# A change to a kernel

A Trainium2 kernel in Tile. Each change is traced through the code before it is run; then its result is given, and at the end why.

## The inputs

From the reference program:

~~~python
D_MODEL = 1024
BATCH = 1
SEQ = 1024
DEPTH = 1
CHUNK = 64
SGU_BLOCK = 128
SGU_WIDTH = D_MODEL
SGU_GROUPS = 8
SGU_GROUP_DIM = SGU_WIDTH // SGU_GROUPS
RWKV_HEAD = 64
RWKV_WIDTH = D_MODEL
RWKV_HEADS = RWKV_WIDTH // RWKV_HEAD
DECAY_LORA = max(32, int(round(1.8 * D_MODEL ** 0.5 / 32)) * 32)
ICLR_LORA = max(32, int(round(1.8 * D_MODEL ** 0.5 / 32)) * 32)
GATE_LORA = max(32, int(round(0.6 * D_MODEL ** 0.8 / 32)) * 32)
D_FF = int(round(8 * D_MODEL / 3 / 128)) * 128
CONV_WIDTH = 3
LN_EPS = 1e-5
GN_EPS = 64e-5
ALPHA = (2.0 * DEPTH) ** 0.25
BETA = (8.0 * DEPTH) ** -0.25
SHIFT_W = 3 * RWKV_WIDTH + DECAY_LORA + ICLR_LORA + GATE_LORA
IN_COLS = 2 * SGU_WIDTH + SHIFT_W + 2 * D_MODEL
IN_SPLITS = [SGU_WIDTH, 2 * SGU_WIDTH, 2 * SGU_WIDTH + SHIFT_W]
RWKV_SPLITS = [RWKV_WIDTH, 2 * RWKV_WIDTH, 3 * RWKV_WIDTH, 3 * RWKV_WIDTH + DECAY_LORA,
               3 * RWKV_WIDTH + DECAY_LORA + ICLR_LORA]
_first_inputs = setup_inputs
~~~

The reference program's inputs, by name, type and shape:

~~~text
x: float32 [1, 1024, 1024]
ln_in_g: float32 [1024]
ln_in_b: float32 [1024]
w_in: float32 [1, 1024, 7456]
b_gate: float32 [1, 2048]
mu_shift: float32 [1, 3360]
sgu_ln_g: float32 [1, 1024]
sgu_ln_b: float32 [1, 1024]
w_s: float32 [1, 8, 128, 128]
b_s: float32 [1, 8, 128]
w0: float32 [1, 1024]
w2: float32 [1, 64, 1024]
a0: float32 [1, 1024]
a2: float32 [1, 64, 1024]
g2: float32 [1, 160, 1024]
k_k: float32 [1, 1024]
k_a: float32 [1, 1024]
r_k: float32 [1, 16, 64]
lnx_g: float32 [1, 1024]
lnx_b: float32 [1, 1024]
w_o: float32 [1, 1024, 1024]
ln1_g: float32 [1, 1024]
ln1_b: float32 [1, 1024]
w_up: float32 [1, 1024, 5376]
conv_w: float32 [1, 3, 2688]
conv_b: float32 [1, 2688]
w_down: float32 [1, 2688, 1024]
ln2_g: float32 [1, 1024]
ln2_b: float32 [1, 1024]
~~~

## The kernel

This version passes the check below. Parts that the changes do not touch are left out, as marked.

~~~python
from contextlib import ExitStack
import numpy as np
import concourse.bass as bass
from concourse import mybir
from concourse._compat import with_exitstack
from concourse.masks import make_identity
F32 = mybir.dt.float32
F32R = mybir.dt.float32r
AF = mybir.ActivationFunctionType
ALU = mybir.AluOpType
AX = mybir.AxisListType
P = 128
D = 1024
S = 1024
HT = 512
KT = 8
NCH = 8
NPAIR = 8
FF = 2688
NF = FF // P
GRP = 3
ALPHA = 2.0 ** 0.25
LN_EPS = 1e-5
GN_EPS = 64e-5
DECAY_C = float(np.exp(-0.5))
C_W0, C_A0, C_KK, C_KA, C_RK, C_LG, C_LB = (8 * i for i in range(7))
C_BGA, C_BGB, C_MUR, C_MUK, C_MUV = (56 + 8 * i for i in range(5))
C_MUL = 96
C_LNG, C_LNB, C_L1G, C_L1B = 99, 107, 115, 123
C_SLG, C_SLB = 131, 139
C_CW = 147
C_CB = C_CW + 3 * NF
NPAR = C_CB + NF
T_U, T_V, T_R, T_K, T_VAL, T_L, T_GA, T_GB = 0, 8, 16, 24, 32, 40, 43, 51
@with_exitstack
def hybrid_block(ctx: ExitStack, tc, x, w_in, pars, rows, bs, ws, lor, w_o, w_up, w_dn, out):
    nc = tc.nc
    V, A, G, T = nc.vector, nc.scalar, nc.gpsimd, nc.tensor
    const = ctx.enter_context(tc.tile_pool(name="const", bufs=1))
    dram = ctx.enter_context(tc.tile_pool(name="dram", bufs=1, space=bass.MemoryType.DRAM))
    tiny = ctx.enter_context(tc.tile_pool(name="tiny", bufs=4))
    xl_d = dram.tile([KT, P, D], F32, name="xl_d")
    v_d = dram.tile([KT, P, KT, P], F32, name="v_d")
    m_d = dram.tile([KT, P, S], F32, name="m_d")
    a_d = [dram.tile([64, 1040], F32, name=f"a_d{i}") for i in range(2)]
    y_d = [dram.tile([64, 1040], F32, name=f"y_d{i}") for i in range(2)]
    x_d = [dram.tile([64, 1040], F32, name=f"x_d{i}") for i in range(2)]
    ident = const.tile([P, P], F32, name="ident")
    make_identity(nc, ident)
    par = const.tile([P, NPAR], F32, name="par")
    nc.sync.dma_start(par, pars)
    omu = const.tile([P, 27], F32, name="omu")
    V.tensor_scalar(omu, par[:, C_MUR:C_MUR + 27], -1.0, 1.0, ALU.mult, ALU.add)
    oka = const.tile([P, 8], F32, name="oka")
    V.tensor_scalar(oka, par[:, C_KA:C_KA + 8], -0.5, 1.0, ALU.mult, ALU.add)
    hpar = const.tile([P, 40], F32, name="hpar")
    for i, b in enumerate((C_W0, C_A0, C_KA, C_BGA, C_BGB)):
        V.tensor_scalar(hpar[:, 8 * i:8 * i + 8], par[:, b:b + 8], 0.5, None, ALU.mult)
    eps_ln = const.tile([P, 1], F32, name="eps_ln")
    G.memset(eps_ln, LN_EPS)
    eps_gn = const.tile([P, 1], F32, name="eps_gn")
    G.memset(eps_gn, GN_EPS)
    tri = const.tile([P, P], F32, name="tri")
# ... lines 64 to 66 left out
    bones = const.tile([P, P], F32R, name="bones")
    V.tensor_copy(bones, tri)
    cm = const.tile([P, P], F32, name="cm")
    V.scalar_tensor_tensor(cm, tri, -1.0 / 64.0, ident, ALU.mult, ALU.add)
    ones = const.tile([P, P], F32, name="ones")
# ... lines 72 to 74 left out
        rs = slice(64 * q, 64 * q + 64)
        G.affine_select(out=tri[rs, 0:64], in_=tri[rs, 0:64], pattern=[[1, 64]], compare_op=ALU.is_gt,
                        fill=0.0, base=0, channel_multiplier=-1)
        G.affine_select(out=tri[rs, 64:128], in_=tri[rs, 64:128], pattern=[[1, 64]], compare_op=ALU.is_ge,
                        fill=0.0, base=0, channel_multiplier=-1)
    bmsk = const.tile([P, 64], F32, name="bmsk")
    G.memset(bmsk, 1.0)
    for q in range(2):
        rs = slice(64 * q, 64 * q + 64)
        G.affine_select(out=bmsk[rs].rearrange("p (b i) -> p b i", i=16), in_=bmsk[rs].rearrange("p (b i) -> p b i", i=16),
                        pattern=[[-16, 4], [0, 16]], compare_op=ALU.is_ge, fill=0.0, base=-16, channel_multiplier=1)
    smask = const.tile([P, P], F32, name="smask")
    G.memset(smask, 1.0)
    G.memset(smask.rearrange("p (c t) -> p c t", t=64)[:, :, 0:1], 0.0)
    def rstd_of(var, eps, scale=1.0, n=1, tag="rs"):
        s = tiny.tile([P, n], F32, name="rs_s", tag=tag + "s")
        A.activation(s, var, AF.Sqrt, bias=eps, scale=scale)
        r = tiny.tile([P, n], F32, name="rs_r", tag=tag + "r")
        V.reciprocal(r, s)
        return r
    def normalize(dst, src):
        st = tiny.tile([P, 2, 6], F32, name="ln_st")
        for q in range(2):
            V.bn_stats(st[:, q, :], src[:, q * HT:(q + 1) * HT])
        mv = tiny.tile([P, 2], F32, name="ln_mv")
        V.bn_aggr(mv, st)
        r = rstd_of(mv[:, 1:2], eps_ln)
        V.tensor_scalar(dst, src, mv[:, 0:1], r, ALU.subtract, ALU.mult)
    def layer_norm(dst, src, g_bc, b_bc):
        normalize(dst, src)
        V.tensor_tensor(dst, dst, g_bc, ALU.mult)
        G.tensor_tensor(dst, dst, b_bc, ALU.add)
    def split(hi, lo, raw, hi_eng="a", lo_eng="g"):
        if hi_eng == "a":
            A.copy(hi, raw)
        else:
            V.tensor_copy(hi, raw)
        (G if lo_eng == "g" else V).tensor_tensor(lo, raw, hi.bitcast(F32), ALU.subtract)
    def mm3(ps, lh, ll, rh, rl, first, last):
        T.matmul(ps, lh, rh, start=first, stop=False)
        T.matmul(ps, lh, rl, start=False, stop=False)
        T.matmul(ps, ll, rh, start=False, stop=last)
    def pool(name, bufs, space=None, side=None):
        kw = {} if space is None else {"space": space}
        return tc.tile_pool(name=name, bufs=bufs, side=side, reuse_waits="tile", **kw)
    PSUM = bass.MemoryType.PSUM
    st_w, st_s, st_t, st_m, st_l = (ExitStack() for _ in range(5))
    tpool = st_t.enter_context(pool("tpool", 1, side="right"))
    xh = [tpool.tile([P, KT, HT], F32R, name=f"xh{h}") for h in range(2)]
    xlo = [tpool.tile([P, KT, HT], F32R, name=f"xlo{h}") for h in range(2)]
    wp = st_w.enter_context(pool("wp", 2))
    sp = st_s.enter_context(pool("sp", 2))
    ps_m = st_m.enter_context(pool("ps_m", 2, PSUM))
    def load_w(t):
        wr = wp.tile([P, D], F32, name="wr", bufs=1)
        nc.sync.dma_start(wr, w_in[t])
        wh = wp.tile([P, D], F32R, name="wh")
        wl = wp.tile([P, D], F32R, name="wl")
        split(wh, wl, wr)
        return wh, wl
    def gemm(w, h, m=P):
        ps = ps_m.tile([P, HT], F32, name="ps")
        for k in range(KT):
            mm3(ps[0:m, :], w[0][:, k * P:k * P + m], w[1][:, k * P:k * P + m],
                xh[h][:, k, :], xlo[h][:, k, :], k == 0, k == KT - 1)
        return ps
    def shifted(pl, dst, ps, prev, mu, om, m=P):
        sh = pl.tile([P, HT + 1], F32, name="sh")
        if prev is None:
            G.memset(sh[0:m, 0:1], 0.0)
        else:
            G.tensor_copy(sh[0:m, 0:1], prev[0:m, :])
        A.mul(sh[0:m, 1:HT + 1], ps[0:m, :], mu[0:m])
        V.scalar_tensor_tensor(dst, ps[0:m, :], om[0:m], sh[0:m, 0:HT], ALU.mult, ALU.add)
        if prev is not None:
            return None
        cr = tiny.tile([P, 1], F32, name="shc")
        G.tensor_copy(cr[0:m, :], sh[0:m, HT:HT + 1])
        return cr
    lo_p = st_l.enter_context(pool("lora", 1))
    wst_w = lo_p.tile([P, S], F32R, name="wst_w")
    wst_a = lo_p.tile([P, S], F32R, name="wst_a")
    gd0 = lo_p.tile([P, S], F32, name="gd0")
    gd1 = lo_p.tile([96, S], F32R, name="gd1")
    wl_, prevs = [], [None] * 3
    def lora(i, h, ps):
        m = (P, P, 32)[i]
        hs = slice(h * HT, (h + 1) * HT)
        sl = gd0[:, hs] if i == 1 else aw.tile([m, HT], F32, name="gd")
# ... lines 164 to 171 left out
        lo = aw.tile([m, HT], F32, name="gdl")
        for rs, dst in parts:
            V.tensor_copy(dst[rs, hs], sl[rs])
            V.tensor_tensor(lo[rs], sl[rs], dst[rs, hs].bitcast(F32), ALU.subtract)
        mv_ = aw.tile([P, HT], F32, name="gdm")
# ... lines 177 to 186 left out
    with ExitStack() as st:
        aw = st.enter_context(pool("aw", 3))
        ps_t = st.enter_context(pool("ps_ta", 4, PSUM))
        def ln_norm(n):
            xt = aw.tile([P, D], F32, name="xt", bufs=6)
            nc.sync.dma_start(xt, x[n * P:(n + 1) * P, :])
            st_ = tiny.tile([P, 2, 6], F32, name="ln_st")
            for q in range(2):
                V.bn_stats(st_[:, q, :], xt[:, q * HT:(q + 1) * HT])
            mv = tiny.tile([P, 2], F32, name="ln_mv")
            V.bn_aggr(mv, st_)
            r = rstd_of(mv[:, 1:2], eps_ln)
            V.scalar_tensor_tensor(mv[:, 0:1], mv[:, 0:1], -1.0, r, ALU.mult, ALU.mult)
            A.activation(xt, xt, AF.Identity, bias=mv[:, 0:1], scale=r)
            nc.sync.dma_start(xl_d[n], xt)
            return xt
        def ln_spread(n, xt):
            h, off = n // 4, (n % 4) * P
            for q in range(2):
                pt = ps_t.tile([P, 4, P], F32, name="pt")
                xf = aw.tile([P, 4, P], F32, name="xf")
                for k in range(4):
                    kk = 4 * q + k
                    T.transpose(pt[:, k, :], xt[:, kk * P:(kk + 1) * P], ident)
                for k in range(4):
                    gk = par[:, C_LNG + 4 * q + k:C_LNG + 4 * q + k + 1]
                    bk_ = par[:, C_LNB + 4 * q + k:C_LNB + 4 * q + k + 1]
                    if q:
                        A.activation(xf[:, k, :], pt[:, k, :], AF.Identity, bias=bk_, scale=gk)
                    else:
                        V.tensor_scalar(xf[:, k, :], pt[:, k, :], gk, bk_, ALU.mult, ALU.add)
                dh = xh[h][:, 4 * q:4 * q + 4, off:off + P]
                V.tensor_copy(dh, xf)
                (G if q else V).tensor_tensor(xlo[h][:, 4 * q:4 * q + 4, off:off + P], xf, dh.bitcast(F32), ALU.subtract)
        SK = 2
# ... lines 222 to 234 left out
        zrow = aw.tile([64, 1040], F32, name="zrow", bufs=1)
# ... lines 236 to 239 left out
    with ExitStack() as st:
        ep = st.enter_context
# ... lines 242 to 244 left out
        sm = ep(pool("sm", 2))
        ps_p = ep(pool("ps_p", 3, PSUM))
        ps_c = ep(pool("ps_c", 2, PSUM))
        ps_y = ep(pool("ps_y", 1, PSUM))
        def ftile(tag="f", dt=F32):
            return fp.tile([P, HT], dt, name=tag, tag=tag, bufs={"f": 5, "ff": 2}[tag])
        def stile():
            return sp.tile([P, HT], F32, name="fs")
        vst = sp.tile([P, HT], F32, name="fv")[:, 0:6 * KT * KT].rearrange("p (n c s) -> p n c s", n=KT, c=KT)
        vmv = const.tile([P, KT, 2], F32, name="vmv")
        vrs = const.tile([P, KT], F32, name="vrs")
        gen = {}
        HD = (slice(0, 64), slice(64, 128))
        def c8(t):
            return t.rearrange("p (c t) -> p c t", t=64)
        def stage_g(p, nm):
            base, mc = {"k": (T_K, 1), "r": (T_R, 0), "v": (T_VAL, 2)}[nm]
            w = load_w(base + p)
            prev = None
            for h in range(2):
                ps = gemm(w, h)
                dst = b2p.tile([P, HT], F32, name="t_" + nm)
                prev = shifted(b1, dst, ps, prev, par[:, C_MUR + 8 * mc + p:C_MUR + 8 * mc + p + 1],
                               omu[:, 8 * mc + p:8 * mc + p + 1])
                gen[nm, p, h] = dst
            if nm == "v":
                raw = b1.tile([P, 3, P], F32, name="lraw")
                nc.sync.dma_start(raw, lor[p][:, 0:3, :])
                g0w = b2p.tile([P, P], F32, name="g0w")
                nc.sync.dma_start(g0w, lor[p][:, 3, :])
                wah = b1.tile([P, 2, P], F32R, name="wah")
                wal = b1.tile([P, P], F32R, name="wal")
                g1w = b2p.tile([96, P], F32R, name="g1w")
                V.tensor_copy(wah, raw[:, 0:2, :])
                for i in range(2):
                    V.tensor_tensor(wal[HD[i]], raw[HD[i], i, :], wah[HD[i], i, :].bitcast(F32), ALU.subtract)
                V.tensor_copy(g1w, raw[0:96, 2, :])
                V.tensor_tensor(g1w[64:96], raw[64:96, 2, :], g1w[64:96].bitcast(F32), ALU.subtract)
                gen["lw", p] = wah, wal, g0w, g1w
        def head_sum(ps, t):
            th, tl = ftile(dt=F32R), ftile(dt=F32R)
            A.copy(th, t)
            G.tensor_tensor(tl, t, th.bitcast(F32), ALU.subtract)
            T.matmul(ps, bones, th, start=True, stop=False)
            T.matmul(ps, bones, tl, start=False, stop=True)
        def stage_a(p, h):
# ... lines 291 to 296 left out
            pk = ps_p.tile([P, HT], F32, name="pp")
# ... lines 298 to 303 left out
            psw = ps_p.tile([P, HT], F32, name="pp")
            psa = ps_p.tile([P, HT], F32, name="pp")
# ... lines 306 to 316 left out
            gam = b2p.tile([P, NCH, 65], F32, name="gam")
# ... lines 318 to 321 left out
            ar = [b2p.tile([P, NCH, 2, 64], F32, name=f"ar{hd}") for hd in range(2)]
            bk = b1.tile([P, NCH, 2, 64], F32, name="bk")
# ... lines 324 to 335 left out
            nb = b2p.tile([P, NCH, 2, 64], F32, name="nb")
            for hd in range(2):
                rs = HD[hd]
                ot = HD[1 - hd]
                for q in range(2):
                    pg = ps_p.tile([P, 4, 2, 64], F32, name="pp")
# ... lines 342 to 352 left out
            bkt = b2p.tile([P, NCH, P], F32, name="bkt")
            for q in range(2):
                pb = ps_p.tile([P, 4, P], F32, name="pp")
# ... lines 356 to 358 left out
            sv = [b2p.tile([P, NCH, 64], F32, name=f"sv{hd}") for hd in range(2)]
            pv = ps_p.tile([P, NCH, 64], F32, name="pp")
# ... lines 361 to 369 left out
            psb = ps_p.tile([P, HT], F32, name="pp")
            head_sum(psb, bo)
            bv = b2p.tile([P, HT], F32, name="bv")
            V.tensor_tensor(bv, psb, v, ALU.mult)
            gen["u", p, h] = (ar, bkt, sv, nb, gam, bv)
        def stage_b(p, h):
            nb = gen["u", p, h][3]
            i = h
            da = b1.tile([64, 16, 16], F32, name="da")
            nc.sync.dma_start(da, a_d[i][:, 0:1024].rearrange("u (s t) -> u s t", t=64)[:, :, 0:16])
            yd = b1.tile([64, 16, 16], F32, name="yd")
            E = V
            E.tensor_copy(yd, da)
            E.memset(yd.rearrange("u s t -> u (s t)")[:, 0:256:17], 1.0)
            for s in range(1, 15):
                n = 15 - s
                tm = b1.tile([64, 64], F32, name="tm", bufs=2)
# ... lines 387 to 390 left out
            xd = b1.tile([64, 16, 16], F32, name="xd")
            E.tensor_copy(xd, yd.rearrange("u s t -> u t s"))
            y1 = b1.tile([P, NCH, 64], F32, name="iy")
            x1 = b1.tile([P, NCH, 64], F32, name="ix")
# ... lines 395 to 399 left out
            def prod(lhs, rhs):
                pr = ps_p.tile([P, NCH, 64], F32, name="pp")
                for c in range(NCH):
                    for rs in HD:
                        T.matmul(pr[rs, c, :], lhs[rs, c], rhs[rs, c], start=True, stop=True)
                return pr
            rw = b1.tile([P, NCH, 64], F32, name="ir")
            V.tensor_tensor(rw, prod(nb[:, :, 0, :], x1), bmsk.unsqueeze(1).to_broadcast([P, NCH, 64]), ALU.mult)
            y = y1
            for k in range(3):
                yn = (b2p if k == 2 else b1).tile([P, NCH, 64], F32, name="y3" if k == 2 else "ix")
                V.tensor_tensor(yn, prod(rw, y), y1, ALU.add)
                y = yn
            y3 = y
            gen["y3", p, h] = y3
        carry = {}
        def stage_chain(p, h):
            ar, bkt, sv, nb, gam, bv = gen["u", p, h]
            y3 = gen["y3", p, h]
            for hd in range(2):
                rs = HD[hd]
                if h == 0:
                    G.memset(sv[hd][rs, 0, :], 0.0)
                else:
                    G.tensor_copy(sv[hd][rs, 0, :], carry[p][rs, :])
            py = ps_y.tile([P, NCH, 64], F32, name="py")
            for c in range(NCH):
                lastc = h == 1 and c == NCH - 1
                px = ps_c.tile([P, 64], F32, name="pc")
                for hd in range(2):
                    T.matmul(px[HD[hd], :], ar[hd][:, c, 0, :], sv[hd][:, c, :], start=True, stop=True)
                xs = sm.tile([P, 64], F32, name="xs")
                V.tensor_copy(xs, px)
                for hd in range(2):
                    T.matmul(py[HD[hd], c, :], ar[hd][:, c, 1, :], sv[hd][:, c, :], start=True, stop=False)
                if not lastc:
                    sgm = sm.tile([P, 64], F32, name="sgm")
                    for hd in range(2):
                        rs = HD[hd]
                        G.tensor_scalar(sgm[rs, :], sv[hd][rs, c, :], gam[rs, c, 64:65], None, ALU.mult)
                pu = ps_c.tile([P, 64], F32, name="pc")
                for rs in HD:
                    T.matmul(pu[rs, :], y3[rs, c, :], xs[rs, :], start=True, stop=True)
                V.tensor_copy(sv[0][HD[0], c, :], pu[HD[0], :])
                V.tensor_copy(sv[1][HD[1], c, :], pu[HD[1], :])
                if not lastc:
                    pst = ps_c.tile([P, 64], F32, name="pc")
                    for hd in range(2):
                        T.matmul(pst[HD[hd], :], bkt[:, c, HD[hd]], sv[hd][:, c, :], start=True, stop=True)
                    if c == NCH - 1:
                        cr = sm.tile([P, 64], F32, name="cr", bufs=1)
                        carry[p] = cr
                        V.scalar_tensor_tensor(cr, pst, gam[:, c, 64:65], sgm, ALU.mult, ALU.add)
                    else:
                        for hd in range(2):
                            rs = HD[hd]
                            V.scalar_tensor_tensor(sv[hd][rs, c + 1, :], pst[rs, :], gam[rs, c, 64:65], sgm[rs, :],
                                                   ALU.mult, ALU.add)
                for hd in range(2):
                    rs = HD[hd]
                    T.matmul(py[rs, c, :], nb[rs, c, 1, :], sv[hd][rs, c, :], start=False, stop=True)
            yq = ftile("ff")
            A.activation(yq, py.rearrange("p c t -> p (c t)"), AF.Square)
            ssq = tiny.tile([P, NCH], F32, name="ssq")
            V.tensor_reduce(ssq, c8(yq), AX.X, ALU.add)
            rg = rstd_of(ssq, eps_gn, scale=1.0 / 64.0, n=NCH, tag="gn")
            yn = ftile("ff")
            V.tensor_tensor(c8(yn), py, rg.unsqueeze(2).to_broadcast([P, NCH, 64]), ALU.mult)
            gen["yn", p, h] = c8(yn)
        def stage_fin(p, h):
            yn, (_, _, g0w, g1w), bv = gen["yn", p, h], gen["lw", p], gen["u", p, h][5]
            pc = lambda base: par[:, base + p:base + p + 1]
            hs = slice(h * HT, (h + 1) * HT)
            pt = ps_p.tile([P, HT], F32, name="pp")
            for c in range(NCH):
                for rs in HD:
                    T.matmul(pt[rs, c * 64:c * 64 + 64], yn[rs, c, :], ident[rs, rs], start=True, stop=True)
            yf = ftile("ff")
            A.activation(yf, pt, AF.Identity, bias=pc(C_LB), scale=pc(C_LG))
            G.tensor_tensor(yf, yf, bv, ALU.add)
            psg = ps_p.tile([P, HT], F32, name="pp")
            T.matmul(psg, g0w, gd0[:, hs], start=True, stop=False)
            T.matmul(psg, g1w, gd1[:, hs], start=False, stop=True)
            yb = sp.tile([P, HT], F32, name="yb")
            V.tensor_tensor(yb, yf, psg, ALU.mult)
            gen["yb", p, h] = yb
        def stage_v(c):
            w = load_w(T_V + c)
            ps = [gemm(w, h) for h in range(2)]
            for h in range(2):
                tg = stile()
                A.activation(tg, ps[h], AF.Gelu)
                pt = ps_m.tile([P, 4, P], F32, name="ps")
# ... lines 493 to 499 left out
        def stage_vstat():
            for n in range(KT):
                V.bn_aggr(vmv[:, n, :], vst[:, n, :, :])
            A.activation(vrs, vmv[:, :, 1], AF.Sqrt, bias=eps_ln)
            V.reciprocal(vrs, vrs)
        def stage_u(p):
            wu = load_w(T_U + p)
            wst = sp.tile([P, P], F32, name="wst", bufs=1)
            nc.scalar.dma_start(wst, ws[p])
            bsb = sp.tile([P, P], F32, name="bsb", bufs=1)
            nc.scalar.dma_start(bsb, bs[p:p + 1, :].partition_broadcast(P))
            gus = []
            for h in range(2):
                pu = gemm(wu, h)
                gu = sp.tile([P, HT], F32, name="gu")
                A.activation(gu, pu, AF.Gelu)
                gus.append(gu)
            vts = []
            for h in range(2):
                vt = sp.tile([P, HT], F32, name="fv").rearrange("p (n c) -> p n c", c=P)
                nc.scalar.dma_start(vt, v_d[p][:, 4 * h:4 * h + 4, :])
                for n in range(4):
                    m = 4 * h + n
                    V.tensor_scalar(vt[:, n, :], vt[:, n, :], vmv[:, m, 0:1], vrs[:, m:m + 1], ALU.subtract, ALU.mult)
                vts.append(vt)
            gen["sgu", p] = gus, vts, wst, bsb
        def stage_z(p):
            gus, vts, wst, bsb = gen["sgu", p]
            pw = ps_m.tile([P, P], F32, name="ps")
            T.transpose(pw, wst, ident)
            wsT = sp.tile([P, P], F32, name="wst", bufs=1)
            A.copy(wsT[0:64, :], pw[0:64, :])
            A.copy(wsT[64:128, 64:128], pw[64:128, 64:128])
            G.memset(wsT[64:128, 0:64], 0.0)
            pr = ps_m.tile([P, P], F32, name="ps")
            T.matmul(pr, ones, wsT, start=True, stop=True)
            V.scalar_tensor_tensor(bsb, pr, par[:, C_SLB + p:C_SLB + p + 1], bsb, ALU.mult, ALU.add)
            for h in range(2):
                pz = ps_m.tile([P, 4, P], F32, name="ps")
                for n in range(4):
                    T.matmul(pz[:, n, :], vts[h][:, n, :], wsT, start=True, stop=True)
                z = stile()
                V.scalar_tensor_tensor(z.rearrange("p (n c) -> p n c", c=P), pz, par[:, C_SLG + p:C_SLG + p + 1],
                                       bsb.unsqueeze(1).to_broadcast([P, 4, P]), ALU.mult, ALU.add)
                G.tensor_tensor(gus[h], gus[h], z, ALU.mult)
        def stage_ga(p):
            gus = gen["sgu", p][0]
            wg = load_w(T_GA + p)
            for h in range(2):
                pg = gemm(wg, h)
                ga = stile()
                A.activation(ga, pg, AF.Tanh, bias=hpar[:, 24 + p:25 + p], scale=0.5)
                V.scalar_tensor_tensor(gus[h], ga, 1.0, gus[h], ALU.add, ALU.mult)
        def stage_gb(p):
            gus = gen["sgu", p][0]
            wb = load_w(T_GB + p)
            for h in range(2):
                pb = gemm(wb, h)
                gb = stile()
                A.activation(gb, pb, AF.Tanh, bias=hpar[:, 32 + p:33 + p], scale=0.5)
                V.scalar_tensor_tensor(gb, gb, 1.0, gen["yb", p, h], ALU.add, ALU.mult)
                V.tensor_tensor(gus[h], gus[h], gb, ALU.add)
                if p + 1 < NPAIR:
                    nc.scalar.dma_start(m_d[p][:, h * HT:(h + 1) * HT], gus[h])
            return gus
        NU = 2 * NPAIR
        for nm in "krv":
# ... lines 567 to 574 left out
        for u in range(NU):
# ... lines 576 to 592 left out
            else:
                stage_gb(p - 1)
            stage_fin(p, h)
            if h == 1 and p + 2 < NPAIR:
                stage_g(p + 2, "k")
                stage_g(p + 2, "r")
        stage_u(NPAIR - 1)
        stage_z(NPAIR - 1)
        stage_ga(NPAIR - 1)
        gus = stage_gb(NPAIR - 1)
    st_l.close()
    st_t.close()
    xp = ctx.enter_context(pool("xp", 1, side="right"))
    x1h = [xp.tile([P, KT, HT], F32R, name=f"x1h{h}") for h in range(2)]
    x1l = [xp.tile([P, KT, HT], F32R, name=f"x1l{h}") for h in range(2)]
    acc = [xp.tile([P, D], F32, name=f"acc{n}") for n in range(KT)]
    with ExitStack() as st:
        wop = st.enter_context(pool("wop", 1))
        ps_o = st.enter_context(pool("ps_o", 3, PSUM))
        ps_t = st.enter_context(pool("ps_to", 3, PSUM))
        woh = [wop.tile([P, D], F32R, name=f"woh{k}") for k in range(KT)]
        wol = [wop.tile([P, D], F32R, name=f"wol{k}") for k in range(KT)]
        for k in range(KT):
            wr = wop.tile([P, D], F32, name="wor", bufs=2)
            nc.sync.dma_start(wr, w_o[k * P:(k + 1) * P, :])
            split(woh[k], wol[k], wr, lo_eng="v" if k % 2 else "g")
        bx = [wop.tile([P, D], F32, name=f"bx{i}") for i in range(2)]
        for i in range(2):
            nc.scalar.dma_start(bx[i], rows[i:i + 1, :].partition_broadcast(P))
            A.mul(bx[i], bx[i], ALPHA)
        C7 = (KT - 1) * P
        for n in range(KT):
            h, off = n // 4, (n % 4) * P
            mr = wp.tile([P, KT, P], F32, name="wr", bufs=1)
            nc.sync.dma_start(mr[:, 0:KT - 1, :], m_d[0:KT - 1, :, n * P:(n + 1) * P].rearrange("k p t -> p k t"))
            mh = wp.tile([P, D], F32R, name="wh")
            ml = wp.tile([P, D], F32R, name="wl")
            split(mh[:, 0:C7], ml[:, 0:C7], mr.rearrange("p k t -> p (k t)")[:, 0:C7], lo_eng="v")
            split(mh[:, C7:D], ml[:, C7:D], gus[h][:, off:off + P], hi_eng="v", lo_eng="v")
            nc.scalar.dma_start(acc[n], xl_d[n])
            G.tensor_tensor(acc[n], acc[n], bx[0], ALU.mult)
            G.tensor_tensor(acc[n], acc[n], bx[1], ALU.add)
            for j in range(2):
                js = slice(j * HT, (j + 1) * HT)
                po = ps_o.tile([P, HT], F32, name="po")
                for k in range(KT):
                    ks = slice(k * P, (k + 1) * P)
                    mm3(po, mh[:, ks], ml[:, ks], woh[k][:, js], wol[k][:, js], k == 0, k == KT - 1)
                V.scalar_tensor_tensor(acc[n][:, js], po, 0.5, acc[n][:, js], ALU.mult, ALU.add)
            normalize(acc[n], acc[n])
            for q in range(2):
                pt = ps_t.tile([P, 4, P], F32, name="pt2")
                xf = wop.tile([P, 4, P], F32, name="xf2", bufs=2)
                for k in range(4):
                    kk = 4 * q + k
                    T.transpose(pt[:, k, :], acc[n][:, kk * P:(kk + 1) * P], ident)
                for k in range(4):
                    kk = 4 * q + k
                    A.activation(xf[:, k, :], pt[:, k, :], AF.Identity, bias=par[:, C_L1B + kk:C_L1B + kk + 1],
                                 scale=par[:, C_L1G + kk:C_L1G + kk + 1])
                dh = x1h[h][:, 4 * q:4 * q + 4, off:off + P]
                V.tensor_copy(dh, xf)
                V.tensor_tensor(x1l[h][:, 4 * q:4 * q + 4, off:off + P], xf, dh.bitcast(F32), ALU.subtract)
    st_m.close()
    st_s.close()
    st_w.close()
    with ExitStack() as st:
        ep = st.enter_context
        fw = ep(pool("fw", 2))
        fs = ep(pool("fs", 2))
        hp = ep(pool("hp", GRP + 1))
        ps_u = ep(pool("ps_u", 4, PSUM))
        ps_d = ep(pool("ps_d", 4, PSUM))
        def load2(src, nm, bufs):
            wr = fw.tile([P, D], F32, name="wr2")
            nc.sync.dma_start(wr, src)
            wh = fw.tile([P, D], F32R, name=nm + "h", bufs=bufs)
            wl = fw.tile([P, D], F32R, name=nm + "l", bufs=bufs)
            split(wh, wl, wr)
            return wh, wl
        def up(w, h):
            ps = ps_u.tile([P, HT], F32, name="pu")
            for k in range(KT):
                mm3(ps, w[0][:, k * P:(k + 1) * P], w[1][:, k * P:(k + 1) * P],
                    x1h[h][:, k, :], x1l[h][:, k, :], k == 0, k == KT - 1)
            return ps
        bc = [fs.tile([P, D], F32, name=f"bf{i}", bufs=1) for i in range(4)]
        for g in range(NF // GRP):
            hh, hl, wd = [], [], []
            for f in range(g * GRP, (g + 1) * GRP):
                wg = load2(w_up[f], "fu", 3)
                wv = load2(w_up[NF + f], "fu", 3)
                wd.append(load2(w_dn[f * P:(f + 1) * P, :], "fd", GRP))
                th = hp.tile([P, S], F32R, name="th")
                tl = hp.tile([P, S], F32R, name="tl")
                gb = fs.tile([P, S + 2], F32, name="gb", bufs=1)
                G.memset(gb[:, 0:2], 0.0)
                cw = lambda i: par[:, C_CW + i * NF + f:C_CW + i * NF + f + 1]
                ts = []
                for h in range(2):
                    pg = up(wg, h)
                    A.copy(gb[:, 2 + h * HT:2 + (h + 1) * HT], pg)
                    t0 = fs.tile([P, HT], F32, name="t0", bufs=3)
                    A.activation(t0, pg, AF.Identity, bias=par[:, C_CB + f:C_CB + f + 1], scale=cw(2))
                    V.scalar_tensor_tensor(t0, gb[:, 1 + h * HT:1 + (h + 1) * HT], cw(1), t0, ALU.mult, ALU.add)
                    V.scalar_tensor_tensor(t0, gb[:, h * HT:(h + 1) * HT], cw(0), t0, ALU.mult, ALU.add)
                    A.activation(t0, t0, AF.Gelu)
                    ts.append(t0)
                for h in range(2):
                    hs = slice(h * HT, (h + 1) * HT)
                    pv = up(wv, h)
                    V.tensor_tensor(ts[h], ts[h], pv, ALU.mult)
                    V.tensor_copy(th[:, hs], ts[h])
                    G.tensor_tensor(tl[:, hs], ts[h], th[:, hs].bitcast(F32), ALU.subtract)
                hh.append(th)
                hl.append(tl)
            if g == 0:
                for i in range(4):
                    nc.scalar.dma_start(bc[i], rows[2 + i:3 + i, :].partition_broadcast(P))
                for i in range(2):
                    A.mul(bc[i], bc[i], ALPHA)
                for n in range(KT):
                    V.tensor_tensor(acc[n], acc[n], bc[0], ALU.mult)
                    (V if n % 2 else G).tensor_tensor(acc[n], acc[n], bc[1], ALU.add)
            for n in range(KT):
                ns = slice(n * P, (n + 1) * P)
                for j in range(2):
                    js = slice(j * HT, (j + 1) * HT)
                    po = ps_d.tile([P, HT], F32, name="pd")
                    for i in range(GRP):
                        mm3(po, hh[i][:, ns], hl[i][:, ns], wd[i][0][:, js], wd[i][1][:, js], i == 0, i == GRP - 1)
                    V.tensor_tensor(acc[n][:, js], acc[n][:, js], po, ALU.add)
                if g == NF // GRP - 1:
                    layer_norm(acc[n], acc[n], bc[2], bc[3])
                    nc.sync.dma_start(out[n * P:(n + 1) * P, :], acc[n])
def _col_tiles(w):
    k, c = w.shape
    n = (c + P - 1) // P
    if n * P != c:
        w = np.concatenate([w, np.zeros((k, n * P - c), w.dtype)], 1)
    return np.ascontiguousarray(w.reshape(k // P, P, n, P).transpose(2, 1, 0, 3).reshape(n, P, (k // P) * P))
def _cols(v):
    v = np.asarray(v).reshape(-1)
    n = (v.size + P - 1) // P
    v = np.concatenate([v, np.zeros(n * P - v.size, v.dtype)])
    return v.reshape(n, P).T
def _layout(inp):
    g = {k: np.asarray(v) for k, v in inp.items()}
    w_in = g["w_in"][0]
# ... lines 742 to 749 left out
    rows = [g["ln_in_g"], g["ln_in_b"], g["ln1_g"][0], g["ln1_b"][0],
            g["ln2_g"][0], g["ln2_b"][0]]
    c = np.ascontiguousarray
    w2, a2, g2 = g["w2"][0], g["a2"][0], g["g2"][0]
    lor = np.stack([np.tile(w2, (2, 1)), np.tile(a2, (2, 1)), np.tile(g2[P:160], (4, 1)), g2[0:P]])
# ... lines 755 to 763 left out
        _col_tiles(c(g["w_up"][0])),
        c(g["w_down"][0]),
    ]
def kernel(**inputs):
# ... lines 768 to 772 left out
    for i, a in enumerate(_layout(inputs)):
        arrays[f"in_{i}_dram"] = a
        args.append(nc.dram_tensor(f"in_{i}_dram", a.shape, mybir.dt.from_np(a.dtype), kind="ExternalInput").ap())
    args.append(nc.dram_tensor("out_0_dram", (S, D), F32, kind="ExternalOutput").ap())
# ... lines 777 to 781 left out
~~~

## The check

Each version is built for the chip and then run in the instruction-level simulator with its race detector on. The run must end, and the outputs must be finite and agree with the reference within bounds. A version can fail by a data race, a semaphore race, a deadlock, NaN or inf, wrong values, a read of memory that it has not written, or a refusal by the build. The simulator fills memory that was never written with NaN and refuses most reads of bytes that still belong to an earlier tile. Tile gives a tile its slot at its first write; tiles of one tag take their slots in the order in which the code first writes them, while other ready work may be reordered; a deadlock over slots is found when the kernel is built.

## Change 1, to the kernel above

~~~diff
--- before.py
+++ after.py
@@ -22,6 +22,7 @@
 ALPHA = 2.0 ** 0.25
 LN_EPS = 1e-5
 GN_EPS = 64e-5
+NOSYNC = mybir.DependencyInfo(mybir.DependencyClass.NoSync, mybir.DependencyReason.DATA)
 DECAY_C = float(np.exp(-0.5))
 C_W0, C_A0, C_KK, C_KA, C_RK, C_LG, C_LB = (8 * i for i in range(7))
 C_BGA, C_BGB, C_MUR, C_MUK, C_MUV = (56 + 8 * i for i in range(5))
@@ -92,18 +93,20 @@
         r = tiny.tile([P, n], F32, name="rs_r", tag=tag + "r")
         V.reciprocal(r, s)
         return r
-    def normalize(dst, src):
+    def ln_stats(src):
         st = tiny.tile([P, 2, 6], F32, name="ln_st")
         for q in range(2):
             V.bn_stats(st[:, q, :], src[:, q * HT:(q + 1) * HT])
         mv = tiny.tile([P, 2], F32, name="ln_mv")
         V.bn_aggr(mv, st)
-        r = rstd_of(mv[:, 1:2], eps_ln)
+        return mv, rstd_of(mv[:, 1:2], eps_ln)
+    def ln_scale(src):
+        mv, r = ln_stats(src)
+        V.scalar_tensor_tensor(mv[:, 0:1], mv[:, 0:1], -1.0, r, ALU.mult, ALU.mult)
+        return r, mv[:, 0:1]
+    def normalize(dst, src):
+        mv, r = ln_stats(src)
         V.tensor_scalar(dst, src, mv[:, 0:1], r, ALU.subtract, ALU.mult)
-    def layer_norm(dst, src, g_bc, b_bc):
-        normalize(dst, src)
-        V.tensor_tensor(dst, dst, g_bc, ALU.mult)
-        G.tensor_tensor(dst, dst, b_bc, ALU.add)
     def split(hi, lo, raw, hi_eng="a", lo_eng="g"):
         if hi_eng == "a":
             A.copy(hi, raw)
@@ -125,18 +128,20 @@
     wp = st_w.enter_context(pool("wp", 2))
     sp = st_s.enter_context(pool("sp", 2))
     ps_m = st_m.enter_context(pool("ps_m", 2, PSUM))
-    def load_w(t):
+    def load_w(t, src=None):
         wr = wp.tile([P, D], F32, name="wr", bufs=1)
-        nc.sync.dma_start(wr, w_in[t])
+        nc.sync.dma_start(wr, w_in[t] if src is None else src)
         wh = wp.tile([P, D], F32R, name="wh")
         wl = wp.tile([P, D], F32R, name="wl")
         split(wh, wl, wr)
         return wh, wl
-    def gemm(w, h, m=P):
-        ps = ps_m.tile([P, HT], F32, name="ps")
+    def gemm(w, h, m=P, xs=None, ps=None):
+        if ps is None:
+            ps = ps_m.tile([P, HT], F32, name="ps")
+        th, tl = (xh, xlo) if xs is None else xs
         for k in range(KT):
             mm3(ps[0:m, :], w[0][:, k * P:k * P + m], w[1][:, k * P:k * P + m],
-                xh[h][:, k, :], xlo[h][:, k, :], k == 0, k == KT - 1)
+                th[h][:, k, :], tl[h][:, k, :], k == 0, k == KT - 1)
         return ps
     def shifted(pl, dst, ps, prev, mu, om, m=P):
         sh = pl.tile([P, HT + 1], F32, name="sh")
@@ -190,14 +195,8 @@
         def ln_norm(n):
             xt = aw.tile([P, D], F32, name="xt", bufs=6)
             nc.sync.dma_start(xt, x[n * P:(n + 1) * P, :])
-            st_ = tiny.tile([P, 2, 6], F32, name="ln_st")
-            for q in range(2):
-                V.bn_stats(st_[:, q, :], xt[:, q * HT:(q + 1) * HT])
-            mv = tiny.tile([P, 2], F32, name="ln_mv")
-            V.bn_aggr(mv, st_)
-            r = rstd_of(mv[:, 1:2], eps_ln)
-            V.scalar_tensor_tensor(mv[:, 0:1], mv[:, 0:1], -1.0, r, ALU.mult, ALU.mult)
-            A.activation(xt, xt, AF.Identity, bias=mv[:, 0:1], scale=r)
+            r, nm = ln_scale(xt)
+            A.activation(xt, xt, AF.Identity, bias=nm, scale=r)
             nc.sync.dma_start(xl_d[n], xt)
             return xt
         def ln_spread(n, xt):
@@ -413,6 +412,10 @@
             y3 = y
             gen["y3", p, h] = y3
         carry = {}
+        def follow(later, earlier):
+            for a in later:
+                for b in earlier:
+                    tc.add_manual_dep(a.ins, b.ins.name, NOSYNC, reason="order of row groups")
         def stage_chain(p, h):
             ar, bkt, sv, nb, gam, bv = gen["u", p, h]
             y3 = gen["y3", p, h]
@@ -422,30 +425,40 @@
                     G.memset(sv[hd][rs, 0, :], 0.0)
                 else:
                     G.tensor_copy(sv[hd][rs, 0, :], carry[p][rs, :])
-            py = ps_y.tile([P, NCH, 64], F32, name="py")
+            py = ps_y.tile([P, NCH // 2, P], F32, name="py")
+            def close(c, hd):
+                rs = HD[hd]
+                return [T.matmul(py[HD[q], c // 2, rs], nb[rs, c - 1 + q, 1, :], sv[hd][rs, c - 1 + q, :],
+                                 start=False, stop=c == NCH - 1 and hd == 1) for q in range(2)]
             for c in range(NCH):
                 lastc = h == 1 and c == NCH - 1
                 px = ps_c.tile([P, 64], F32, name="pc")
                 for hd in range(2):
                     T.matmul(px[HD[hd], :], ar[hd][:, c, 0, :], sv[hd][:, c, :], start=True, stop=True)
                 xs = sm.tile([P, 64], F32, name="xs")
-                V.tensor_copy(xs, px)
+                A.copy(xs, px)
+                yo = py[HD[c % 2], c // 2, :]
                 for hd in range(2):
-                    T.matmul(py[HD[hd], c, :], ar[hd][:, c, 1, :], sv[hd][:, c, :], start=True, stop=False)
+                    T.matmul(yo[:, HD[hd]], ar[hd][:, c, 1, :], sv[hd][:, c, :],
+                             start=c < 2 and hd == 0, stop=False)
                 if not lastc:
                     sgm = sm.tile([P, 64], F32, name="sgm")
                     for hd in range(2):
                         rs = HD[hd]
-                        G.tensor_scalar(sgm[rs, :], sv[hd][rs, c, :], gam[rs, c, 64:65], None, ALU.mult)
+                        A.mul(sgm[rs, :], sv[hd][rs, c, :], gam[rs, c, 64:65])
                 pu = ps_c.tile([P, 64], F32, name="pc")
                 for rs in HD:
                     T.matmul(pu[rs, :], y3[rs, c, :], xs[rs, :], start=True, stop=True)
                 V.tensor_copy(sv[0][HD[0], c, :], pu[HD[0], :])
                 V.tensor_copy(sv[1][HD[1], c, :], pu[HD[1], :])
+                ys = close(c, 0) if c % 2 else []
+                pst = ps_c.tile([P, 64], F32, name="pc")
+                ms = [T.matmul(pst[HD[hd], :], bkt[:, c, HD[hd]], sv[hd][:, c, :], start=True, stop=True)
+                      for hd in range(2)]
+                follow(ms, ys)
+                if c % 2:
+                    follow(close(c, 1), ms)
                 if not lastc:
-                    pst = ps_c.tile([P, 64], F32, name="pc")
-                    for hd in range(2):
-                        T.matmul(pst[HD[hd], :], bkt[:, c, HD[hd]], sv[hd][:, c, :], start=True, stop=True)
                     if c == NCH - 1:
                         cr = sm.tile([P, 64], F32, name="cr", bufs=1)
                         carry[p] = cr
@@ -455,25 +468,22 @@
                             rs = HD[hd]
                             V.scalar_tensor_tensor(sv[hd][rs, c + 1, :], pst[rs, :], gam[rs, c, 64:65], sgm[rs, :],
                                                    ALU.mult, ALU.add)
-                for hd in range(2):
-                    rs = HD[hd]
-                    T.matmul(py[rs, c, :], nb[rs, c, 1, :], sv[hd][rs, c, :], start=False, stop=True)
             yq = ftile("ff")
-            A.activation(yq, py.rearrange("p c t -> p (c t)"), AF.Square)
+            yf = py.rearrange("p c n -> p (c n)")
+            A.activation(yq, yf, AF.Square)
             ssq = tiny.tile([P, NCH], F32, name="ssq")
             V.tensor_reduce(ssq, c8(yq), AX.X, ALU.add)
             rg = rstd_of(ssq, eps_gn, scale=1.0 / 64.0, n=NCH, tag="gn")
             yn = ftile("ff")
-            V.tensor_tensor(c8(yn), py, rg.unsqueeze(2).to_broadcast([P, NCH, 64]), ALU.mult)
-            gen["yn", p, h] = c8(yn)
+            V.tensor_tensor(c8(yn), c8(yf), rg.unsqueeze(2).to_broadcast([P, NCH, 64]), ALU.mult)
+            gen["yn", p, h] = yn
         def stage_fin(p, h):
             yn, (_, _, g0w, g1w), bv = gen["yn", p, h], gen["lw", p], gen["u", p, h][5]
             pc = lambda base: par[:, base + p:base + p + 1]
             hs = slice(h * HT, (h + 1) * HT)
             pt = ps_p.tile([P, HT], F32, name="pp")
-            for c in range(NCH):
-                for rs in HD:
-                    T.matmul(pt[rs, c * 64:c * 64 + 64], yn[rs, c, :], ident[rs, rs], start=True, stop=True)
+            for i in range(4):
+                T.transpose(pt[:, i * P:(i + 1) * P], yn[:, i * P:(i + 1) * P], ident)
             yf = ftile("ff")
             A.activation(yf, pt, AF.Identity, bias=pc(C_LB), scale=pc(C_LG))
             G.tensor_tensor(yf, yf, bv, ALU.add)
@@ -525,17 +535,17 @@
             gen["sgu", p] = gus, vts, wst, bsb
         def stage_z(p):
             gus, vts, wst, bsb = gen["sgu", p]
-            pw = ps_m.tile([P, P], F32, name="ps")
+            pw = ps_p.tile([P, P], F32, name="pp")
             T.transpose(pw, wst, ident)
             wsT = sp.tile([P, P], F32, name="wst", bufs=1)
             A.copy(wsT[0:64, :], pw[0:64, :])
             A.copy(wsT[64:128, 64:128], pw[64:128, 64:128])
             G.memset(wsT[64:128, 0:64], 0.0)
-            pr = ps_m.tile([P, P], F32, name="ps")
+            pr = ps_p.tile([P, P], F32, name="pp")
             T.matmul(pr, ones, wsT, start=True, stop=True)
             V.scalar_tensor_tensor(bsb, pr, par[:, C_SLB + p:C_SLB + p + 1], bsb, ALU.mult, ALU.add)
             for h in range(2):
-                pz = ps_m.tile([P, 4, P], F32, name="ps")
+                pz = ps_p.tile([P, 4, P], F32, name="pp")
                 for n in range(4):
                     T.matmul(pz[:, n, :], vts[h][:, n, :], wsT, start=True, stop=True)
                 z = stile()
@@ -598,28 +608,40 @@
                 stage_g(p + 2, "r")
         stage_u(NPAIR - 1)
         stage_z(NPAIR - 1)
-        stage_ga(NPAIR - 1)
-        gus = stage_gb(NPAIR - 1)
     st_l.close()
-    st_t.close()
-    xp = ctx.enter_context(pool("xp", 1, side="right"))
-    x1h = [xp.tile([P, KT, HT], F32R, name=f"x1h{h}") for h in range(2)]
-    x1l = [xp.tile([P, KT, HT], F32R, name=f"x1l{h}") for h in range(2)]
-    acc = [xp.tile([P, D], F32, name=f"acc{n}") for n in range(KT)]
     with ExitStack() as st:
         wop = st.enter_context(pool("wop", 1))
         ps_o = st.enter_context(pool("ps_o", 3, PSUM))
         ps_t = st.enter_context(pool("ps_to", 3, PSUM))
-        woh = [wop.tile([P, D], F32R, name=f"woh{k}") for k in range(KT)]
-        wol = [wop.tile([P, D], F32R, name=f"wol{k}") for k in range(KT)]
-        for k in range(KT):
-            wr = wop.tile([P, D], F32, name="wor", bufs=2)
-            nc.sync.dma_start(wr, w_o[k * P:(k + 1) * P, :])
-            split(woh[k], wol[k], wr, lo_eng="v" if k % 2 else "g")
-        bx = [wop.tile([P, D], F32, name=f"bx{i}") for i in range(2)]
+        woh, wol = [None] * KT, [None] * KT
+        for nm in "raw l0 l1 l2 l3 xf h7 h0 h1 h2 h3 h4 l4 l5 l6 h5 l7 h6".split():
+            if nm == "raw":
+                raws = [wop.tile([P, D], F32, name="wor", bufs=4) for _ in range(4)]
+            elif nm == "xf":
+                xfs = [wop.tile([P, 4, P], F32, name="xf2", bufs=2) for _ in range(2)]
+            else:
+                (woh if nm[0] == "h" else wol)[int(nm[1])] = wop.tile([P, D], F32R, name="wo" + nm)
+        def load_wo(ks):
+            for k in ks:
+                wr = raws[k] if k < 4 else wop.tile([P, D], F32, name="wor", bufs=4)
+                nc.sync.dma_start(wr, w_o[k * P:(k + 1) * P, :])
+                split(woh[k], wol[k], wr, hi_eng="v" if k % 2 else "a", lo_eng="v" if k % 2 else "g")
+        L = NPAIR - 1
+        load_wo((0, 1))
+        load_wo((2, 3))
+        stage_ga(L)
+        load_wo((4, 5))
+        gus = stage_gb(L)
+        load_wo((6, 7))
+        bx = [wop.tile([P, D], F32, name="wor", bufs=4) for i in range(2)]
         for i in range(2):
             nc.scalar.dma_start(bx[i], rows[i:i + 1, :].partition_broadcast(P))
             A.mul(bx[i], bx[i], ALPHA)
+        st_t.close()
+        xp = ctx.enter_context(pool("xp", 1, side="right"))
+        x1h = [xp.tile([P, KT, HT], F32R, name=f"x1h{h}") for h in range(2)]
+        x1l = [xp.tile([P, KT, HT], F32R, name=f"x1l{h}") for h in range(2)]
+        acc = [xp.tile([P, D], F32, name=f"acc{n}") for n in range(KT)]
         C7 = (KT - 1) * P
         for n in range(KT):
             h, off = n // 4, (n % 4) * P
@@ -640,9 +662,12 @@
                     mm3(po, mh[:, ks], ml[:, ks], woh[k][:, js], wol[k][:, js], k == 0, k == KT - 1)
                 V.scalar_tensor_tensor(acc[n][:, js], po, 0.5, acc[n][:, js], ALU.mult, ALU.add)
             normalize(acc[n], acc[n])
+            if n == KT - 1:
+                wg0, wv0 = load_w(0, w_up[0]), load_w(0, w_up[NF])
+                up0 = [gemm(wg0, 0, xs=(x1h, x1l))]
             for q in range(2):
                 pt = ps_t.tile([P, 4, P], F32, name="pt2")
-                xf = wop.tile([P, 4, P], F32, name="xf2", bufs=2)
+                xf = xfs[q] if n == 0 else wop.tile([P, 4, P], F32, name="xf2", bufs=2)
                 for k in range(4):
                     kk = 4 * q + k
                     T.transpose(pt[:, k, :], acc[n][:, kk * P:(kk + 1) * P], ident)
@@ -653,15 +678,15 @@
                 dh = x1h[h][:, 4 * q:4 * q + 4, off:off + P]
                 V.tensor_copy(dh, xf)
                 V.tensor_tensor(x1l[h][:, 4 * q:4 * q + 4, off:off + P], xf, dh.bitcast(F32), ALU.subtract)
-    st_m.close()
+            if n == KT - 1:
+                up0.append(gemm(wv0, 0, xs=(x1h, x1l)))
     st_s.close()
-    st_w.close()
     with ExitStack() as st:
         ep = st.enter_context
         fw = ep(pool("fw", 2))
         fs = ep(pool("fs", 2))
         hp = ep(pool("hp", GRP + 1))
-        ps_u = ep(pool("ps_u", 4, PSUM))
+        ps_u = ep(pool("ps_u", 2, PSUM))
         ps_d = ep(pool("ps_d", 4, PSUM))
         def load2(src, nm, bufs):
             wr = fw.tile([P, D], F32, name="wr2")
@@ -670,18 +695,32 @@
             wl = fw.tile([P, D], F32R, name=nm + "l", bufs=bufs)
             split(wh, wl, wr)
             return wh, wl
-        def up(w, h):
-            ps = ps_u.tile([P, HT], F32, name="pu")
-            for k in range(KT):
-                mm3(ps, w[0][:, k * P:(k + 1) * P], w[1][:, k * P:(k + 1) * P],
-                    x1h[h][:, k, :], x1l[h][:, k, :], k == 0, k == KT - 1)
-            return ps
-        bc = [fs.tile([P, D], F32, name=f"bf{i}", bufs=1) for i in range(4)]
+        def up(w, h, own=False):
+            return gemm(w, h, xs=(x1h, x1l), ps=ps_u.tile([P, HT], F32, name="pu") if own else None)
+        def load_bc(i0):
+            bc = [fs.tile([P, D], F32, name=f"bf{i}", bufs=1) for i in range(2)]
+            for i in range(2):
+                nc.scalar.dma_start(bc[i], rows[i0 + i:i0 + i + 1, :].partition_broadcast(P))
+            return bc
+        def finish(n, bc):
+            mv, r = ln_stats(acc[n])
+            nm = tiny.tile([P, 1], F32, name="ln_nm", tag="rss")
+            V.scalar_tensor_tensor(nm, mv[:, 0:1], -1.0, r, ALU.mult, ALU.mult)
+            cut = HT if n < KT - 1 else 704
+            for j, js in enumerate((slice(0, cut), slice(cut, D))):
+                aj = acc[n][:, js]
+                if j or n < KT - 1:
+                    A.activation(aj, aj, AF.Identity, bias=nm, scale=r)
+                else:
+                    V.tensor_scalar(aj, aj, mv[:, 0:1], r, ALU.subtract, ALU.mult)
+                (G if j else V).tensor_tensor(aj, aj, bc[0][:, js], ALU.mult)
+                (V if n == KT - 1 and not j else G).tensor_tensor(aj, aj, bc[1][:, js], ALU.add)
+                nc.sync.dma_start(out[n * P:(n + 1) * P, js], aj)
         for g in range(NF // GRP):
             hh, hl, wd = [], [], []
             for f in range(g * GRP, (g + 1) * GRP):
-                wg = load2(w_up[f], "fu", 3)
-                wv = load2(w_up[NF + f], "fu", 3)
+                wg = load2(w_up[f], "fu", 2) if f else wg0
+                wv = load_w(0, w_up[NF + f]) if f else wv0
                 wd.append(load2(w_dn[f * P:(f + 1) * P, :], "fd", GRP))
                 th = hp.tile([P, S], F32R, name="th")
                 tl = hp.tile([P, S], F32R, name="tl")
@@ -690,7 +729,7 @@
                 cw = lambda i: par[:, C_CW + i * NF + f:C_CW + i * NF + f + 1]
                 ts = []
                 for h in range(2):
-                    pg = up(wg, h)
+                    pg = up(wg, h, True) if f or h else up0[0]
                     A.copy(gb[:, 2 + h * HT:2 + (h + 1) * HT], pg)
                     t0 = fs.tile([P, HT], F32, name="t0", bufs=3)
                     A.activation(t0, pg, AF.Identity, bias=par[:, C_CB + f:C_CB + f + 1], scale=cw(2))
@@ -700,20 +739,21 @@
                     ts.append(t0)
                 for h in range(2):
                     hs = slice(h * HT, (h + 1) * HT)
-                    pv = up(wv, h)
+                    pv = up(wv, h) if f or h else up0[1]
                     V.tensor_tensor(ts[h], ts[h], pv, ALU.mult)
                     V.tensor_copy(th[:, hs], ts[h])
                     G.tensor_tensor(tl[:, hs], ts[h], th[:, hs].bitcast(F32), ALU.subtract)
                 hh.append(th)
                 hl.append(tl)
             if g == 0:
-                for i in range(4):
-                    nc.scalar.dma_start(bc[i], rows[2 + i:3 + i, :].partition_broadcast(P))
+                bc = load_bc(2)
                 for i in range(2):
                     A.mul(bc[i], bc[i], ALPHA)
                 for n in range(KT):
                     V.tensor_tensor(acc[n], acc[n], bc[0], ALU.mult)
                     (V if n % 2 else G).tensor_tensor(acc[n], acc[n], bc[1], ALU.add)
+            if g == NF // GRP - 1:
+                bc = load_bc(4)
             for n in range(KT):
                 ns = slice(n * P, (n + 1) * P)
                 for j in range(2):
@@ -723,8 +763,9 @@
                         mm3(po, hh[i][:, ns], hl[i][:, ns], wd[i][0][:, js], wd[i][1][:, js], i == 0, i == GRP - 1)
                     V.tensor_tensor(acc[n][:, js], acc[n][:, js], po, ALU.add)
                 if g == NF // GRP - 1:
-                    layer_norm(acc[n], acc[n], bc[2], bc[3])
-                    nc.sync.dma_start(out[n * P:(n + 1) * P, :], acc[n])
+                    finish(n, bc)
+    st_m.close()
+    st_w.close()
 def _col_tiles(w):
     k, c = w.shape
     n = (c + P - 1) // P
~~~

### Trace

1. Hunks in order.
 - `NOSYNC` constant added.
 - `normalize` split into `ln_stats`/`ln_scale`; `layer_norm` dropped.
 - `load_w` takes `src`; `gemm` takes `xs` and `ps`.
 - `ln_norm` calls `ln_scale`.
 - `follow` adds manual order edges.
 - `stage_chain`: `py` becomes `[P, 4, 128]`, closing matmuls go in pairs, `xs` and `sgm` move to ScalarE, `pst` is always computed.
 - `stage_fin`: four full transposes.
 - `stage_z`: PSUM tiles move from tag `ps` to `pp`.
 - Tail: `stage_ga`/`stage_gb` of pair 7 run inside the `wop` block; `wor` gets 4 buffers, and `bx` shares them; `st_t.close()` moves later.
 - `up0` gemms are hoisted into `n == 7`; `wp` and `ps_m` live on through the FFN; `ps_u` drops to 2.
 - `bc` is loaded in two pairs; `finish` replaces `layer_norm`.

2. Layout of `py`. Trip c=0: `yo = py[0:64, 0, :]`, head 0 in columns 0:64, head 1 in 64:128. Trip c=1: `py[64:128, 0, :]`. Trip c=6 writes `py[0:64, 3, :]`, and c=7 writes `py[64:128, 3, :]`. Partition is now (chunk parity, t), and column is (pair, head, value). `close(1, 0)` writes `py[HD[q], 0, 0:64]` from `nb[0:64, q, 1, :]` and `sv[0][0:64, q, :]`: chunk q, head 0, into the place that chunk q's `ar` product used. `close(7, 1)` takes chunks 6 and 7, head 1. Every chunk and head is closed exactly once.

3. Does the reader match that layout? `c8(yq)` groups 64 columns, hence one (pair, head) at one time per partition, and the sum runs over values: still the per-head statistic. `T.transpose(pt[:, i*P:(i+1)*P], yn[:, i*P:(i+1)*P], ident)` turns [(parity, t), (head, value)] into [(head, value), (parity, t)], so columns 128i to 128i+127 are chunks 2i and 2i+1 in time order. That is what `yf`, with `bv`, expects.

4. Written bits. `start=c < 2 and hd == 0`: c=0 clears quadrants 0-1 of the whole bank, c=1 clears quadrants 2-3. The Trainium skill's PSUM page says a start clears the bank over the written quadrants, and a later matmul without it overwrites where the bit is clear and adds where it is set. So head 1 at c=0 overwrites, c=2 in fresh columns overwrites, and each close adds. Could c=0 head 1 be scheduled ahead of the starting head 0, its region being disjoint? Tile orders same-bank accesses within one tensor, giving two TensorE instructions queue order, so no. The start at c=1 leaves quadrants 0-1 alone. `stop` falls on both halves at `close(7, 1)`.

5. Row tiles. `close(c, 0)` uses rows 0:64 and `close(c, 1)` rows 64:128, both into the same quadrants of `py`. The PSUM page says that different row tiles writing one bank and quadrant together collide. Queue order alone would not hold them apart. `follow(ms, ys)` and `follow(close(c, 1), ms)` put the two `pst` matmuls between them. Those contract over `bkt[:, c, HD[hd]]` with `sv[hd][:, c, :]`, all 128 rows, so they occupy both row groups, and the TensorE page has matmuls start and complete in program order. After `close(c, 1)` the next `py` write is an `ar` matmul over all 128 rows. For the last chunk `pst` is computed purely for this, since it stands outside `if not lastc`. Within one close the two matmuls share a row tile and differ in quadrants.

6. Is the edge direction a cycle risk? `tc.add_manual_dep(a.ins, b.ins.name, ...)` hands over the later instruction object and the earlier one's name. Read as "a depends on b", it follows program order: ys, ms, second close. No cycle arises in that reading, and it fits the call's form of attaching a name to an instruction.

7. Slots of `pc` (2): px takes slot 0, pu slot 1, pst slot 0 after the `xs` copy, next px slot 1 after the two V copies, next pu slot 0 after the state update. At h=1, c=7 `pst` has no reader and is released after its matmuls. `ms` waits on `ys`, which wait on `sv` and `py`, neither of which waits on `pc` again. `sv` chunk c-1 still holds its u values at the close, since the only later writes go to c and c+1.

8. Engine legality. `A.copy(xs, px)` reads PSUM on ScalarE, legal. `A.mul(sgm[rs, :], sv..., gam[rs, c, 64:65])` is a per-partition scale from SBUF, legal. The V write over `sv[hd][rs, c, :]` comes after that read in program order and is a tracked dependency.

9. `stage_z` on `pp` (3 slots): pw is freed by the copies to `wsT`, pr by the `bsb` operation, each pz by its V operation. None waits for a later `pp` tile, and `vts` comes from DMA. `ps_p` is still open at `stage_z(NPAIR - 1)`.

10. Late `stage_ga(L)`. With `stage_gb(L)` it needs `xh`, `xlo` (open until `st_t.close()`, now later), `wp`, `ps_m`, `sp` (for `fs`, `gu`, `yb`) and `hpar`; all open. The pair pools are closed, and it touches none of them. PSUM there: 2 + 3 + 3 = 8 banks.

11. `wop`. The name list covers h0 to h7 and l0 to l7 once each. `wor` has 4 slots: raws 0-3 for k=0..3, k=4..7 reuse them after their splits, then `bx` reuses those of k=4,5. No `wor` tile follows, so `bx` lives through the loop. Size before: 64 + 8 + 8 + 4 = 84 KiB; after: 64 + 16 + 4 = 84 KiB. The peak with `xp` is unchanged.

12. FFN space. Before: `xp` 96, `fw` 8+24+24 = 56, `fs` about 26, `hp` 32, so about 210 KiB. After: `xp` 96, `wp` 20, `fw` 8+16+24 = 48, `fs` about 18, `hp` 32, so about 214 KiB. The passing code's `wop` phase already holds 84 + 96 + 20 + 17 = 217 KiB with the same constants, so 214 fits. PSUM: 2 + 2 + 4 = 8.

13. Hoisted gemms. At n=7, `gemm(wg0, 0, xs=(x1h, x1l))` reads `x1h[0]`, written in full by n=0..3. `wg0` takes the `wh` slot of n=6, `wv0` that of n=7 after the `po` matmuls, which come earlier in the code. `up0` holds both `ps` slots. In FFN f=0, `up0[0]` is consumed at h=0, h=1 uses `ps_u`, and `up(wv, 1)` takes the slot of `up0[0]`. At f=1 `load_w` waits for `wg0`, last read at f=0, h=1, which is earlier. No slot cycle.

14. `finish` and `bc`. `load_bc(2)` gives rows 2,3 (ln1), scaled by ALPHA; `load_bc(4)` gives rows 4,5 (ln2), unscaled. The one slot per tag is freed by the g=0 readers. `nm` is -mean·r in tag `rss` with 4 slots, so `Identity` gives (x-mean)·r. The slices 0:cut and cut:1024 cover the row. Pool closes: `sp` above `wp`, then the FFN pools, then `ps_m` and `wp`: nested.

15. Left out: `stage_a`, `stage_v` and the body of the unit loop; nothing printed suggests that they read `yn` or `py`. The riskiest new access is the pair of closes from two row tiles into one `py` bank; `follow(ms, ys)` and `follow(close(c, 1), ms)` with full-row `pst` matmuls close it. The residue is the edge convention and hidden lines. The forecast is that the version passes.

Verdict before the run: it passes the check (chance of passing: 85 in 100).

### Result

The version failed with a data race.

~~~text
PsumBankConflict: PSUM bank conflict (core 0): PE WRITE(py_1803) and the earlier PE WRITE(py_1803) both use PSUM bank 7, partitions 64-95, and nothing orders them: the earlier instruction is PE instruction #885 and engine PE is only synchronized with PE instructions through #874. PSUM collision: two Tensor Engine matmuls from different row tiles (stationary operands at SBUF partitions 0 and 64, tiling mode 64x64) write the same PSUM bank quadrant (partitions 64-127 and 64-127) without ordering. The PE array runs different row tiles of one tiling mode concurrently; on trn2 this is NRT error 1004 (PSUM_COLLISION) at 4 or more fp32 columns per matmul and silently wrong sums at 1-2 columns.
Prior Instruction I-1840 :  PE Matmult wait:S[DVE_49]>=317 out=[dt.float32@py_1803_set+32768:[[512, 64], [1, 64]]] in=[dt.float32@sv0_1036_set+64:[[512, 64], [1, 64]], dt.float32@nb_992_set+192:[[1024, 64], [1, 64]]] start_tensor_calc=False stop_tensor_calc=False tile_size=(64, 64) tile_position=(0, 64) 
Current Instruction I-1845 :  PE Matmult out=[dt.float32@py_1803_set+32832:[[512, 64], [1, 64]]] in=[dt.float32@sv1_1037_set+32832:[[512, 64], [1, 64]], dt.float32@nb_992_set+65728:[[1024, 64], [1, 64]]] start_tensor_calc=False stop_tensor_calc=False tile_size=(64, 64) tile_position=(64, 64) 
~~~

## Trying a fix

The message pairs two writes of bank 7 at c=1: the earlier is `close(1, 0)` with q=1, reading `sv0` at position (0, 64); the later is `close(1, 1)` with q=1, reading `sv1` at (64, 64). The earlier is PE #885, but PE is synchronized only through #874. The change made both heads of a chunk write the same quadrants, and separates them by `follow` edges alone. Those are NoSync: they give position in the queue, not completion. The repair tried here puts a completion wait between the closes. Issuing head 1's `pu` matmul after `ys` supplies it: the copy into `sv[1]` waits for that matmul, `ms[1]` waits for the copy, and `close(c, 1)` follows `ms`. This also covers c=7 and needs no bank.

~~~diff
--- before.py
+++ after.py
@@ -448,9 +448,12 @@
                         A.mul(sgm[rs, :], sv[hd][rs, c, :], gam[rs, c, 64:65])
                 pu = ps_c.tile([P, 64], F32, name="pc")
-                for rs in HD:
-                    T.matmul(pu[rs, :], y3[rs, c, :], xs[rs, :], start=True, stop=True)
-                V.tensor_copy(sv[0][HD[0], c, :], pu[HD[0], :])
-                V.tensor_copy(sv[1][HD[1], c, :], pu[HD[1], :])
-                ys = close(c, 0) if c % 2 else []
+                ys = []
+                for hd in range(2):
+                    rs = HD[hd]
+                    mu = T.matmul(pu[rs, :], y3[rs, c, :], xs[rs, :], start=True, stop=True)
+                    follow([mu], ys)
+                    V.tensor_copy(sv[hd][rs, c, :], pu[rs, :])
+                    if hd == 0 and c % 2:
+                        ys = close(c, 0)
                 pst = ps_c.tile([P, 64], F32, name="pc")
                 ms = [T.matmul(pst[HD[hd], :], bkt[:, c, HD[hd]], sv[hd][:, c, :], start=True, stop=True)
~~~

Both members of `close(c, 0)` now precede a `pu` matmul whose completion VectorE awaits before PE reaches `close(c, 1)`. The reverse pair is ordered too: `close(c, 1)` precedes the next `ar` products, which the next `sv` copies must await. The added edges follow program order, so no cycle is expected, and no tile or slot is added. The remaining risk is a later fault in the rewritten tail, hidden by this early stop. Chance of passing: 77 in 100.

The patched version passed the check.

The run confirms that the patched version passes; it was not run on a chip. The patch cures the fault, since a completion wait now separates the closes. It gives up some overlap: head 1's `pu` matmul no longer directly follows head 0's. That holds on even trips too, where `ys` is empty but the same-bank copy still comes between, more order than needed. `follow(ms, ys)` is left redundant for `ms[1]`; no run tested it alone.

## Why change 1 failed

The rule that decides the case comes from the message and from the Trainium skill's PSUM page: two matmuls from different row tiles of one tiling mode must not write one bank quadrant at the same time, and software has to keep them apart.

The original kernel wrote `py[rs, c, :]` from rows `rs`, so each quadrant met one 64-row tile, besides the full-row `ar` matmuls.

Chip harm is unclear, as the failing version was not run there.

The trace in hindsight. Step 5 went wrong. It found the right pair and said "Queue order alone would not hold them apart", then accepted queue order: "they occupy both row groups, and the TensorE page has matmuls start and complete in program order". Starting and completing in order is not exclusion; the same TensorE page shows matmuls in different row tiles overlapping, starting about 4 ns apart. That a full-row matmul acts as a barrier was assumed from no page.

The printed code showed the gap. The second close's operands, `nb` and `sv[1]`, do not depend on the first close, and the head-1 `pst` matmul already needed that `sv[1]`, so the second close itself awaited nothing new, and no wait between the two closes covered the first.

Step 15 named this access as the riskiest and closed it with the same lines. Step 6 tested the edges only for direction, not for what they enforce.

To carry over. When a change makes two row tiles write one PSUM bank quadrant, look for a real wait that covers the earlier write, such as on another engine's result from a later matmul; a NoSync edge or a full-row matmul in between did not satisfy this check.
